# A change to a kernel

A Trainium2 kernel in Tile. Each change is traced through the code before it is run; then its result is given, and at the end why.

## The inputs

From the reference program:

~~~python
D_MODEL = 1024
BATCH = 1
SEQ = 256
DEPTH = 1
D_MIX = D_MODEL
D_SSM = D_MIX // 2
D_ATTN = D_MIX - D_SSM
SSM_GROUP = 16
N_SSM_GROUPS = D_SSM // SSM_GROUP
SSM_STATE = 64
DT_MIN = 1e-3
DT_MAX = 1e-1
HEAD_DIM = 64
N_HEADS = D_ATTN // HEAD_DIM
MOBA_BLOCK = 256
MOBA_TOPK = 3
Q_CHUNK = 16
D_FF = -(-8 * D_MODEL // (3 * 256)) * 256
RMS_EPS = 1e-6
kernel_name = "hybrid_s5_moba_block"
_first_inputs = setup_inputs
_narrow_inputs = setup_inputs
~~~

The reference program's inputs, by name, type and shape:

~~~text
x: float32 [1, 256, 1024]
g_pre_mix: float32 [1, 1024]
w_in: float32 [1, 1024, 2048]
ssm_a_re: float32 [1, 32, 64]
ssm_a_im: float32 [1, 32, 64]
ssm_log_dt: float32 [1, 32]
ssm_b_re: float32 [1, 32, 64, 16]
ssm_b_im: float32 [1, 32, 64, 16]
ssm_c_re: float32 [1, 32, 16, 64]
ssm_c_im: float32 [1, 32, 16, 64]
ssm_d: float32 [1, 32, 16]
w_glu: float32 [1, 512, 512]
b_glu: float32 [1, 512]
g_ssm_out: float32 [1, 512]
g_attn_out: float32 [1, 512]
w_out: float32 [1, 1024, 1024]
g_post_mix: float32 [1, 1024]
g_pre_ffn: float32 [1, 1024]
w_gate: float32 [1, 1024, 2816]
w_up: float32 [1, 1024, 2816]
w_down: float32 [1, 2816, 1024]
g_post_ffn: float32 [1, 1024]
~~~

## The kernel

This version passes the check below. Parts that the changes do not touch are left out, as marked.

~~~python
import math
from contextlib import ExitStack
import concourse.bass as bass
import concourse.tile as tile
from concourse import mybir
from concourse.masks import make_identity
from concourse._compat import with_exitstack
F32 = mybir.dt.float32
F32R = mybir.dt.float32r
I32 = mybir.dt.int32
AF = mybir.ActivationFunctionType
ALU = mybir.AluOpType
AX = mybir.AxisListType
P = 128
D = 1024
DH = 512
S = 256
NT = 2
NK = D // P
NH = 8
HD = 64
DFF = 2816
NG = DFF // 256
GP = 16
T4 = 4
NC = S // T4
EPS = 1e-6
RND = 12582912.0
NEG = -1.0e30
def _f32_parts(v, bits):
    parts = []
    for b in bits:
        e = math.floor(math.log2(abs(v))) + 1
        q = 2.0 ** (b - e)
        p = math.floor(v * q) / q
        parts.append(p)
        v -= p
    return parts + [v]
TWO_PI = _f32_parts(2.0 * math.pi, (11, 11))
TWO_PI[2] = 2.0 * math.pi - TWO_PI[0] - TWO_PI[1]
LN2 = [0.693145751953125, math.log(2.0) - 0.693145751953125]
@with_exitstack
def hybrid_layer_kernel(
    ctx: ExitStack,
    tc: tile.TileContext,
# ... lines 46 to 48 left out
    dbg=lambda name, ap: None,
):
    nc = tc.nc
    const = ctx.enter_context(tc.tile_pool(name="const", bufs=1))
    ring = ctx.enter_context(tc.tile_pool(name="ring", bufs=1))
    act = ctx.enter_context(tc.tile_pool(name="act", bufs=1))
    work = ctx.enter_context(tc.tile_pool(name="work", bufs=2))
    small = ctx.enter_context(tc.tile_pool(name="small", bufs=2))
    mixer = ExitStack()
    ssm = mixer.enter_context(tc.tile_pool(name="ssm", bufs=1))
    ps_a = ctx.enter_context(tc.tile_pool(name="ps_a", bufs=4, space=bass.MemoryType.PSUM))
    ps_w = ctx.enter_context(tc.tile_pool(name="ps_w", bufs=4, space=bass.MemoryType.PSUM))
    def bank(pool, name):
        return pool.tile([P, 512], F32, name=name, tag="b")
# ... lines 63 to 76 left out
        gs = slice(256 * g, 256 * (g + 1))
# ... lines 78 to 80 left out
    class Weights:
        def __init__(self, ahead):
            self.ahead, self.ready, self.made = ahead, {}, 0
        def make(self, n):
            while self.made < min(n, len(pieces)):
                src, nk = pieces[self.made]
                halves = []
                for h in range(2):
                    ks = slice(h * nk // 2, (h + 1) * nk // 2)
                    v = dict(k=nk // 2)
                    raw = ring.tile([P, 1024], F32, name="raw", tag="raw", bufs=3)
                    hi = ring.tile([P, 1024], F32R, name="w_hi", tag="w_hi", bufs=5)
                    lo = ring.tile([P, 1024], F32R, name="w_lo", tag="w_lo", bufs=5)
                    nc.sync.dma_start(out=raw.rearrange("p (k n) -> p k n", **v), in_=src[:, ks])
                    nc.scalar.copy(out=hi, in_=raw)
                    nc.vector.tensor_tensor(out=lo, in0=raw, in1=hi.bitcast(F32), op=ALU.subtract)
                    halves.append((hi.rearrange("p (k n) -> p k n", **v), lo.rearrange("p (k n) -> p k n", **v)))
                self.ready[self.made] = halves
                self.made += 1
        def get(self, i):
            self.make(i + 1 + self.ahead)
            per = []
            for hi, lo in self.ready.pop(i):
                per += [(hi[:, k], lo[:, k]) for k in range(hi.shape[1])]
            return per
    W = Weights(2)
    def split_out(hi, lo, src):
        nc.scalar.copy(out=hi, in_=src)
        nc.vector.tensor_tensor(out=lo, in0=src, in1=hi.bitcast(F32), op=ALU.subtract)
    def mm3(acc, lhs, rhs, start, stop):
        (ah, al), (bh, bl) = lhs, rhs
        nc.tensor.matmul(out=acc, lhsT=ah, rhs=bh, start=start, stop=False)
        nc.tensor.matmul(out=acc, lhsT=ah, rhs=bl, start=False, stop=False)
        nc.tensor.matmul(out=acc, lhsT=al, rhs=bh, start=False, stop=stop)
    x_v = x[0].rearrange("(t c j) d -> t j c d", t=NT, j=T4)
    out_v = out[0].rearrange("(t c j) d -> t j c d", t=NT, j=T4)
    x_sb = [act.tile([P, D], F32, name=f"x{t}") for t in range(NT)]
    for t in range(NT):
        for j in range(T4):
            (nc.sync if j % 2 == 0 else nc.scalar).dma_start(out=x_sb[t][32 * j:32 * j + 32, :], in_=x_v[t, j])
    par_a = ssm.tile([32, P], F32, name="par_a")
    par_b = ssm.tile([32, P], F32, name="par_b")
    gains = const.tile([32, P], F32, name="gains")
    ldt = ssm.tile([GP, 2], F32, name="ldt")
    nc.gpsimd.memset(gains, 0.0)
    pair = "(gp g) p -> gp (g p)"
    nc.gpsimd.dma_start(out=gains[0:8, :], in_=g_pre_mix[0].rearrange("(k p) -> k p", p=P))
    nc.gpsimd.dma_start(out=gains[8:12, :], in_=g_ssm_out[0].rearrange("(k p) -> k p", p=P))
    nc.gpsimd.dma_start(out=gains[12:16, :], in_=g_attn_out[0].rearrange("(k p) -> k p", p=P))
    nc.gpsimd.dma_start(out=par_a[0:GP, :], in_=ssm_a_re[0].rearrange(pair, g=2))
    nc.gpsimd.dma_start(out=par_a[GP:32, :], in_=ssm_a_im[0].rearrange(pair, g=2))
    nc.gpsimd.dma_start(out=ldt, in_=ssm_log_dt[0].rearrange("(gp g) -> gp g", g=2))
    for j in range(T4):
        nc.gpsimd.dma_start(out=par_b[GP:32, 32 * j:32 * j + 32], in_=ssm_d[0].rearrange(pair, g=2))
    b_nat = ssm.tile([32, 2048], F32, name="b_nat", tag="k8", bufs=4)
    c_nat = ssm.tile([32, 2048], F32, name="c_nat", tag="k8", bufs=4)
    trip = "(gp g) a b -> gp (g a b)"
    nc.gpsimd.dma_start(out=b_nat[0:GP, :], in_=ssm_b_re[0].rearrange(trip, g=2))
    nc.gpsimd.dma_start(out=b_nat[GP:32, :], in_=ssm_b_im[0].rearrange(trip, g=2))
    for row, c in ((0, ssm_c_re), (GP, ssm_c_im)):
        for g in range(2):
            nc.gpsimd.dma_start(out=c_nat[row:row + GP].rearrange("r (h g p) -> r g h p", h=16, g=2)[:, g],
                                in_=c[0].rearrange("(gp g) h p -> g gp h p", g=2)[g])
    ident = const.tile([P, P], F32, name="ident")
    make_identity(nc, ident)
    W.make(2)
    mask = const.tile([P, 2 * P], F32, name="mask")
    nc.gpsimd.memset(mask, 0.0)
    for j in range(T4):
        m = mask[32 * j:32 * j + 32, P:]
        nc.gpsimd.affine_select(out=m, in_=m, pattern=[[-1, T4], [-T4, 32]], compare_op=ALU.is_ge, fill=NEG,
                                base=j, channel_multiplier=T4)
    b_glu_sb = const.tile([P, DH], F32, name="b_glu_sb")
    nc.gpsimd.dma_start(out=b_glu_sb, in_=b_glu.broadcast_to([P, DH]))
    def rsqrt_mean(ssq, n, tag):
        v = small.tile([P, 1], F32, name="rs_v", tag=tag + "v")
        y = small.tile([P, 1], F32, name="rs_y", tag=tag + "y")
        q = small.tile([P, 1], F32, name="rs_q", tag=tag + "q")
        nc.vector.tensor_scalar(out=v, in0=ssq, scalar1=1.0 / n, scalar2=EPS, op0=ALU.mult, op1=ALU.add)
        nc.vector.tensor_scalar(out=y.bitcast(I32), in0=v.bitcast(I32), scalar1=1, scalar2=None,
                                op0=ALU.arith_shift_right)
        nc.vector.tensor_scalar(out=y.bitcast(I32), in0=y.bitcast(I32), scalar1=-1, scalar2=0x5F3759DF,
                                op0=ALU.mult, op1=ALU.add)
        for _ in range(3):
            nc.vector.tensor_tensor(out=q, in0=y, in1=y, op=ALU.mult)
            nc.vector.scalar_tensor_tensor(out=q, in0=q, scalar=-0.5, in1=v, op0=ALU.mult, op1=ALU.mult)
            nc.vector.scalar_tensor_tensor(out=y, in0=q, scalar=1.5, in1=y, op0=ALU.add, op1=ALU.mult)
        return y
    def transposed(src, t, dst_hi, dst_lo, nkt, gain=None):
        for k0 in range(0, nkt, 4):
            n = min(4, nkt - k0)
            tp = bank(ps_w, "tp")
            for i in range(n):
                nc.tensor.transpose(out=tp[:, 128 * i:128 * (i + 1)],
                                    in_=src[:, 128 * (k0 + i):128 * (k0 + i + 1)], identity=ident)
            if gain is None:
                v = tp[:, :128 * n].rearrange("p (k t) -> p k t", k=n)
                split_out(dst_hi[:, k0:k0 + n, 128 * t:128 * (t + 1)], dst_lo[:, k0:k0 + n, 128 * t:128 * (t + 1)], v)
            else:
                for i in range(n):
                    g = gain[:, k0 + i:k0 + i + 1]
                    hi = dst_hi[:, k0 + i, 128 * t:128 * (t + 1)]
                    lo = dst_lo[:, k0 + i, 128 * t:128 * (t + 1)]
                    v = tp[:, 128 * i:128 * (i + 1)]
                    nc.scalar.activation(out=hi, in_=v, func=AF.Copy, scale=g)
                    nc.vector.scalar_tensor_tensor(out=lo, in0=v, scalar=g, in1=hi.bitcast(F32),
                                                   op0=ALU.mult, op1=ALU.subtract)
    def sumsq(src, tag, n):
        s = small.tile([P, 1], F32, name="ssq", tag=tag)
        junk = ssm.tile([P, D], F32, name="junk", tag="k4", bufs=8)
        nc.scalar.activation(out=junk[:, :n], in_=src, func=AF.Square, accum_out=s)
        return s
    gt = bank(ps_w, "gt")
    nc.tensor.transpose(out=gt[:, 64:96], in_=gains, identity=ident[0:32, 0:32])
    nc.vector.tensor_copy(out=par_b[0:GP, :].rearrange("g (a p) -> g a p", a=2),
                          in_=ldt.unsqueeze(2).broadcast_to([GP, 2, 64]))
    nc.tensor.transpose(out=gt[:, 0:32], in_=par_a, identity=ident[0:32, 0:32])
    nc.tensor.transpose(out=gt[:, 32:64], in_=par_b, identity=ident[0:32, 0:32])
    par = const.tile([P, 96], F32, name="par")
    nc.vector.tensor_copy(out=par, in_=gt[:, 0:96])
    a_re, a_im, l_dt, d_sk = (par[:, 16 * i:16 * (i + 1)] for i in range(4))
    gain_pre, gain_ssm, gain_att = par[:, 64:72], par[:, 72:76], par[:, 76:80]
    dbg("par", par)
    xt_hi = act.tile([P, NK, S], F32R, name="xt_hi", tag="xt_hi")
    xt_lo = act.tile([P, NK, S], F32R, name="xt_lo", tag="xt_lo")
    for t in range(NT):
        r = rsqrt_mean(sumsq(x_sb[t], "ss0", D), D, "r0")
        xs = ssm.tile([P, D], F32, name="xs", tag="k4", bufs=8)
        nc.vector.tensor_scalar(out=xs, in0=x_sb[t], scalar1=r, scalar2=None, op0=ALU.mult)
        transposed(xs, t, xt_hi, xt_lo, NK, gain_pre)
    dbg("xt_hi", xt_hi.bitcast(F32)); dbg("xt_lo", xt_lo.bitcast(F32))
    def xs_pair(k, t):
        s = slice(128 * t, 128 * (t + 1))
        return xt_hi[:, k, s], xt_lo[:, k, s]
    def sm(name):
        return ssm.tile([P, GP], F32, name=name)
    def tt(out, a, b, op, eng=None):
        (eng or nc.vector).tensor_tensor(out=out, in0=a, in1=b, op=op)
    def stt(out, a, s, b, op0, op1):
        nc.vector.scalar_tensor_tensor(out=out, in0=a, scalar=s, in1=b, op0=op0, op1=op1)
    def ts(out, a, s1, s2, op0, op1):
        nc.vector.tensor_scalar(out=out, in0=a, scalar1=s1, scalar2=s2, op0=op0, op1=op1)
    half_pi = const.tile([P, 1], F32, name="half_pi")
    nc.vector.memset(half_pi, math.pi / 2)
    def exp_exact(out, src, n):
        a, k, r = sm(n + "a"), sm(n + "k"), sm(n + "r")
        ki = ssm.tile([P, GP], I32, name=n + "i")
# ... lines 228 to 255 left out
    lam_r = ssm.tile([P, T4, GP], F32, name="lam_r")
    lam_i = ssm.tile([P, T4, GP], F32, name="lam_i")
    tt(lam_r[:, 0], mag, cos_a, ALU.mult)
    tt(lam_i[:, 0], mag, sin_a, ALU.mult)
    def cmul(zr, zi, ar, ai, br, bi):
        tt(tmp, ar, br, ALU.mult)
        tt(tmp2, ai, bi, ALU.mult)
        tt(zr, tmp, tmp2, ALU.subtract)
        tt(tmp, ar, bi, ALU.mult)
        tt(tmp2, ai, br, ALU.mult)
        tt(zi, tmp, tmp2, ALU.add)
    for k, (i, j) in ((1, (0, 0)), (2, (1, 0)), (3, (1, 1))):
        cmul(lam_r[:, k], lam_i[:, k], lam_r[:, i], lam_i[:, i], lam_r[:, j], lam_i[:, j])
    lam_rn = ssm.tile([P, T4, GP], F32, name="lam_rn")
    lam_in = ssm.tile([P, T4, GP], F32, name="lam_in")
    ts(lam_rn, lam_r, -1.0, None, ALU.mult, ALU.bypass)
    ts(lam_in, lam_i, -1.0, None, ALU.mult, ALU.bypass)
    cf_r = ssm.tile([P, T4, GP], F32, name="cf_r")
    cf_i = ssm.tile([P, T4, GP], F32, name="cf_i")
# ... lines 275 to 284 left out
    tt(c_r, tmp, den, ALU.mult)
    tt(tmp, lam_i[:, 0], a_re, ALU.mult)
    tt(tmp2, nr, a_im, ALU.mult)
    tt(tmp, tmp, tmp2, ALU.subtract)
    tt(c_i, tmp, den, ALU.mult)
    for k in range(3):
        cmul(cf_r[:, 2 - k], cf_i[:, 2 - k], lam_r[:, k], lam_i[:, k], c_r, c_i)
    mag4 = sm("mag4")
    tt(mag4, mag, mag, ALU.mult)
    tt(mag4, mag4, mag4, ALU.mult)
    decay = ssm.tile([P, GP, NC], F32, name="decay")
    nc.gpsimd.tensor_copy(out=decay, in_=mag4.unsqueeze(2).broadcast_to([P, GP, NC]))
    nc.gpsimd.memset(decay[:, :, 0:1], 0.0)
    fr, fh = sm("fr"), sm("fh")
    ts(fr, red, 0.5 / math.pi, None, ALU.mult, ALU.bypass)
    ts(fh, fr, 3072.0, 3072.0, ALU.add, ALU.subtract)
    tt(fr, fr, fh, ALU.subtract)
    c4i = ssm.tile([P, NC], I32, name="c4i")
    c4 = ssm.tile([P, NC], F32, name="c4")
    nc.gpsimd.iota(c4i, pattern=[[T4, NC]], base=0, channel_multiplier=0)
    nc.vector.tensor_copy(out=c4, in_=c4i)
    pha = ssm.tile([P, GP, NC], F32, name="pha", tag="k4", bufs=8)
    phb = ssm.tile([P, GP, NC], F32, name="phb", tag="k4", bufs=8)
    phc = ssm.tile([P, GP, NC], F32, name="phc", tag="k4", bufs=8)
    c4b = c4.unsqueeze(1).broadcast_to([P, GP, NC])
    tt(pha, c4b, fh.unsqueeze(2).broadcast_to([P, GP, NC]), ALU.mult, nc.gpsimd)
    tt(phb, c4b, fr.unsqueeze(2).broadcast_to([P, GP, NC]), ALU.mult, nc.gpsimd)
    tt(phc, pha, phb, ALU.add, nc.gpsimd)
    ts(phc, phc, RND, RND, ALU.add, ALU.subtract)
    tt(pha, pha, phc, ALU.subtract)
    tt(pha, pha, phb, ALU.add)
    rot_c = ssm.tile([P, GP, NC], F32, name="rot_c")
    rot_s = ssm.tile([P, GP, NC], F32, name="rot_s")
    nc.scalar.activation(out=rot_s, in_=pha, func=AF.Sin, scale=2.0 * math.pi * (1.0 - 1e-7))
    nc.scalar.activation(out=phb, in_=pha, func=AF.Abs)
    nc.scalar.activation(out=rot_c, in_=phb, func=AF.Sin, scale=-2.0 * math.pi, bias=half_pi)
    b_ps, c_ps = bank(ps_w, "b_ps"), bank(ps_w, "c_ps")
    for h in range(16):
        nc.tensor.transpose(out=b_ps[:, 32 * h:32 * h + 32],
                            in_=b_nat.rearrange("r (q h) -> r h q", h=16)[:, h, :], identity=ident[0:32, 0:32])
    for h in range(16):
        nc.tensor.transpose(out=c_ps[:, 32 * h:32 * h + 32],
                            in_=c_nat[:, 128 * h:128 * (h + 1)], identity=ident[0:32, 0:32])
    b_sb = work.tile([P, 2, GP, 16], F32, name="b_sb", tag="k2", bufs=5)
    c_sb = work.tile([P, 2, GP, 16], F32, name="c_sb", tag="k2", bufs=5)
    nc.scalar.copy(out=b_sb, in_=b_ps.rearrange("p (h r g) -> p r g h", h=16, r=2))
    nc.scalar.copy(out=c_sb, in_=c_ps.rearrange("p (h r g) -> p r g h", h=16, r=2))
    bp_r = ssm.tile([P, GP, T4, 2, 16], F32, name="bp_r", tag="k8", bufs=4)
    bp_i = ssm.tile([P, GP, T4, 2, 16], F32, name="bp_i", tag="k8", bufs=4)
    cm_r = ssm.tile([P, GP, T4 + 1, 2, 16], F32, name="cm_r")
    cm_i = ssm.tile([P, GP, T4 + 1, 2, 16], F32, name="cm_i")
    for tl in (bp_r, bp_i, cm_r, cm_i):
        nc.gpsimd.memset(tl, 0.0)
    def expand(eng, m, wr, wi, zr, zi, op_r, op_i, t1, t2):
        shp = [P, T4, GP, 16]
        wide = lambda w: w.unsqueeze(3).broadcast_to(shp)
        mat = lambda n: m[:, n].unsqueeze(1).broadcast_to(shp)
        for (n1, w1), (n2, w2), z, op in (((0, wr), (1, wi), zr, op_r), ((0, wi), (1, wr), zi, op_i)):
            tt(t1, mat(n1), wide(w1), ALU.mult, eng)
            tt(t2, mat(n2), wide(w2), ALU.mult, eng)
            for g in range(2):
                hs = slice(64 * g, 64 * (g + 1))
                tt(z[hs, :, :, g, :].rearrange("p g j h -> p j g h"), t1[hs], t2[hs], op, eng)
    big = [P, T4, GP, 16]
    vt1 = ssm.tile(big, F32, name="vt1", tag="k4", bufs=8)
    vt2 = ssm.tile(big, F32, name="vt2", tag="k4", bufs=8)
    pt1 = ssm.tile(big, F32, name="pt1", tag="k4", bufs=8)
    pt2 = ssm.tile(big, F32, name="pt2", tag="k4", bufs=8)
# ... lines 353 to 356 left out
        nc.scalar.copy(out=cm_r[hs, :, 0, g, :], in_=c_sb[hs, 0])
        nc.scalar.mul(out=cm_i[hs, :, 0, g, :], in_=c_sb[hs, 1], mul=-1.0)
    dbg("bp_r", bp_r); dbg("cm_r", cm_r); dbg("cm_i", cm_i); dbg("rot_c", rot_c); dbg("rot_s", rot_s)
    bm_r = ssm.tile([P, GP, P], F32, name="bm_r", tag="k8", bufs=4)
    bm_i = ssm.tile([P, GP, P], F32, name="bm_i", tag="k8", bufs=4)
    for src, dst in ((bp_r, bm_r), (bp_i, bm_i)):
        for q in range(4):
            tp = bank(ps_w, "tp")
            for i in range(4):
                nc.tensor.transpose(out=tp[:, 128 * i:128 * (i + 1)],
                                    in_=src[:, 4 * q + i].rearrange("p j g h -> p (j g h)"), identity=ident)
            nc.scalar.copy(out=dst[:, 4 * q:4 * q + 4], in_=tp.rearrange("p (g q) -> p g q", g=4))
    toep = ssm.tile([P, GP, T4, 32], F32, name="toep")
    nc.gpsimd.memset(toep, 0.0)
    diag = ssm.tile([32, 4, 32], F32, name="diag")
    for q in range(4):
        kp = bank(ps_w, "kp")
        kv = kp[0:32].rearrange("a (g i h) -> a g i h", g=4, i=T4)
        for i in range(4):
            gp = 4 * q + i
            o = kp[0:32, 128 * i:128 * (i + 1)]
            for n, (b, c) in enumerate(((bp_r, cm_r), (bp_i, cm_i))):
                nc.tensor.matmul(out=o, lhsT=b[:, gp, 3].rearrange("p g h -> p (g h)"),
                                 rhs=c[:, gp, 0:4].rearrange("p k g h -> p (k g h)"),
                                 start=(i == 0 and n == 0), stop=(i == 3 and n == 1))
        tt(diag, ident[0:32, 0:32].unsqueeze(1).broadcast_to([32, 4, 32]),
           d_sk[0:32, 4 * q:4 * q + 4].unsqueeze(2).broadcast_to([32, 4, 32]), ALU.mult, nc.gpsimd)
        tt(kv[:, :, 0], kv[:, :, 0], diag, ALU.add)
        for j in range(T4):
            o = toep[32 * j:32 * j + 32, 4 * q:4 * q + 4, j:T4, :]
            if j % 2 == 0:
                nc.scalar.copy(out=o, in_=kv[:, :, 0:T4 - j])
            else:
                nc.vector.tensor_copy(out=o, in_=kv[:, :, 0:T4 - j])
    dbg("toep", toep); dbg("bm_r", bm_r); dbg("bm_i", bm_i)
    u_ps = [bank(ps_a, "u_ps") for _ in range(NT)]
    for hk in range(2):
        w = W.get(hk)
        for t in range(NT):
            for i in range(4):
                k = 4 * hk + i
                mm3(u_ps[t], xs_pair(k, t), w[i], k == 0, k == NK - 1)
    u_t = ssm.tile([P, NT, GP, 32], F32, name="u_t")
    for t in range(NT):
        nc.vector.transpose(out=u_t[:, t].rearrange("p g c -> p (g c)"), in_=u_ps[t])
    dbg("u_t", u_t)
    z_act = ssm.tile([P, NT, GP, 32], F32, name="z_act", tag="k4", bufs=8)
    HG = GP // 2
    k4 = lambda n: ssm.tile([P, GP, NC], F32, name=n, tag="k4", bufs=8)
    yr, yi, t1, t2, t3, t4 = (k4(n) for n in ("yr", "yi", "t1", "t2", "t3", "t4"))
    pv = lambda t: t.rearrange("p (g c) -> p g c", c=NC)
    fl = lambda t: t.rearrange("p g c -> p (g c)")
    for hf in range(2):
        gs = slice(HG * hf, HG * (hf + 1))
        s_r, s_i = bank(ps_w, "s_r"), bank(ps_w, "s_i")
        for i in range(HG):
            gp = HG * hf + i
            for sp, bm in ((s_r, bm_r), (s_i, bm_i)):
                nc.tensor.matmul(out=sp[:, NC * i:NC * (i + 1)], lhsT=bm[:, gp], rhs=u_t[:, :, gp, :],
# ... lines 416 to 423 left out
        for y in (yr, yi):
            nc.vector.tensor_tensor_scan(out=fl(y[:, gs]), data0=fl(decay[:, gs]), data1=fl(y[:, gs]), initial=0.0,
                                         op0=ALU.mult, op1=ALU.add)
        tt(t1[:, gs], yr[:, gs], rc, ALU.mult)
        tt(t2[:, gs], yi[:, gs], rs, ALU.mult)
        tt(t3[:, gs], yr[:, gs], rs, ALU.mult, nc.gpsimd)
        tt(t4[:, gs], yi[:, gs], rc, ALU.mult, nc.gpsimd)
        tt(t1[:, gs], t1[:, gs], t2[:, gs], ALU.subtract)
        tt(t3[:, gs], t3[:, gs], t4[:, gs], ALU.add, nc.gpsimd)
        yp = bank(ps_w, "yp")
        for i in range(HG):
            gp = HG * hf + i
            o = yp[:, NC * i:NC * (i + 1)]
            nc.tensor.matmul(out=o, lhsT=toep[:, gp].rearrange("p i h -> p (i h)"), rhs=u_t[:, :, gp, :],
                             start=(i == 0), stop=False)
            for n, (cm, xx) in enumerate(((cm_r, t1), (cm_i, t3))):
                nc.tensor.matmul(out=o[:, 1:], lhsT=cm[:, gp, 1:].rearrange("p k g h -> p (k g h)"),
                                 rhs=xx[:, gp, 0:NC - 1], start=False, stop=(i == HG - 1 and n == 1))
        nc.scalar.activation(out=z_act[:, :, gs, :].rearrange("p t g c -> p g t c"),
                             in_=yp.rearrange("p (g t c) -> p g t c", g=HG, t=NT), func=AF.Gelu_apprx_tanh)
    y_sb = [work.tile([P, DH], F32, name=f"y{t}", tag="k2", bufs=5) for t in range(NT)]
    for t in range(NT):
        nc.vector.transpose(out=y_sb[t], in_=z_act[:, t].rearrange("p g c -> p (g c)"))
        dbg(f"y{t}", y_sb[t])
    qk = ssm.tile([P, 2, 4, S], F32, name="qk", tag="k8", bufs=4)
    for sec in range(2):
        acc = [bank(ps_a, "qk_ps") for _ in range(2)]
# ... lines 451 to 458 left out
        for i in range(2):
# ... lines 460 to 462 left out
            else:
                nc.scalar.copy(out=qk[:, sec, 2 * i:2 * i + 2], in_=v)
    v_ps = [bank(ps_a, "v_ps") for _ in range(NT)]
    for hk in range(2):
        w = W.get(6 + hk)
        for t in range(NT):
            for i in range(4):
                k = 4 * hk + i
                mm3(v_ps[t], xs_pair(k, t), w[i], k == 0, k == NK - 1)
    v_sb = ssm.tile([P, NT, NH, HD], F32, name="v_sb", tag="k4", bufs=8)
    for t in range(NT):
        nc.scalar.copy(out=v_sb[:, t], in_=v_ps[t].rearrange("p (h d) -> p h d", h=NH))
    mix_hi = ssm.tile([P, NK, S], F32R, name="mix_hi", tag="k8", bufs=4)
    mix_lo = ssm.tile([P, NK, S], F32R, name="mix_lo", tag="k8", bufs=4)
    def into_mix(y, t, k0, gain, ssq_n, scale, tag):
        r = rsqrt_mean(sumsq(y, "ss" + tag, DH), ssq_n, "r" + tag)
        ys = work.tile([P, DH], F32, name="ys", tag="k2", bufs=5)
        nc.vector.tensor_scalar(out=ys, in0=y, scalar1=r, scalar2=scale, op0=ALU.mult, op1=ALU.mult)
        transposed(ys, t, mix_hi[:, k0:k0 + 4], mix_lo[:, k0:k0 + 4], 4, gain)
    for t in range(NT):
        nk = P * (t + 1)
        per = 512 // nk
        sc = ssm.tile([P, NH, nk], F32, name="sc", tag="k4" if t == 0 else "k8", bufs=8 if t == 0 else 4)
        mx = small.tile([P, NH], F32, name="mx")
        sm_ = small.tile([P, NH], F32, name="sum")
        for h0 in range(0, NH, 2 * per):
            sp = [bank(ps_w, "sp") for _ in range(2)]
            for i in range(2 * per):
                h = h0 + i
                rows = slice(HD * (h % 2), HD * (h % 2 + 1))
                nc.tensor.matmul(out=sp[h % 2][:, nk * (i // 2):nk * (i // 2 + 1)],
# ... lines 494 to 501 left out
        for h in range(NH):
            nc.scalar.activation(out=sc[:, h], in_=sc[:, h], func=AF.Exp, scale=HD ** -0.5,
                                 bias=mx[:, h:h + 1], accum_out=sm_[:, h:h + 1])
        pt = ssm.tile([P, NH, t + 1, P], F32, name="pt", tag="k4" if t == 0 else "k8", bufs=8 if t == 0 else 4)
        for h0 in range(0, NH, per):
            tp = bank(ps_w, "tp")
            for i in range(4):
                h, kt = h0 + i // (t + 1), i % (t + 1)
                nc.tensor.transpose(out=tp[:, P * i:P * (i + 1)], in_=sc[:, h, P * kt:P * (kt + 1)], identity=ident)
            dst = pt[:, h0:h0 + per].rearrange("p h k q -> p (h k q)")
            (nc.scalar.copy if (h0 // per) % 2 else nc.vector.tensor_copy)(out=dst, in_=tp)
        av = bank(ps_w, "av")
        for h in range(NH):
            for kt in range(t + 1):
                nc.tensor.matmul(out=av[:, HD * h:HD * (h + 1)], lhsT=pt[:, h, kt], rhs=v_sb[:, kt, h],
                                 start=(h == 0 and kt == 0), stop=(h == NH - 1 and kt == t))
        nc.vector.reciprocal(out=sm_, in_=sm_)
        at = work.tile([P, NH, HD], F32, name="at", tag="k2", bufs=5)
        tt(at, av.rearrange("p (h d) -> p h d", h=NH), sm_.unsqueeze(2).broadcast_to([P, NH, HD]), ALU.mult)
        dbg(f"at{t}", at)
        into_mix(at.rearrange("p h d -> p (h d)"), t, 4, gain_att, DH, 1.0, "a")
    yt_hi = ssm.tile([P, 4, S], F32R, name="yt_hi", tag="k4", bufs=8)
    yt_lo = ssm.tile([P, 4, S], F32R, name="yt_lo", tag="k4", bufs=8)
# ... lines 525 to 527 left out
    for t in range(NT):
        zp = bank(ps_w, "zp")
        for k in range(4):
            ts_ = slice(P * t, P * (t + 1))
            mm3(zp, (yt_hi[:, k, ts_], yt_lo[:, k, ts_]), w[k], k == 0, k == 3)
        zs = work.tile([P, DH], F32, name="zs", tag="k2", bufs=5)
        tt(zs, zp, b_glu_sb, ALU.add)
        nc.scalar.activation(out=zs, in_=zs, func=AF.Tanh, scale=0.5)
        stt(zs, zs, 1.0, y_sb[t], ALU.add, ALU.mult)
        into_mix(zs, t, 0, gain_ssm, 4.0 * DH, 0.5, "s")
    dbg("mix_hi", mix_hi.bitcast(F32)); dbg("mix_lo", mix_lo.bitcast(F32))
    g_rows = ssm.tile([P, 2, D], F32, name="g_rows", tag="k8", bufs=4)
    g_mix_sb, g_ffn_sb = g_rows[:, 0], g_rows[:, 1]
    nc.gpsimd.dma_start(out=g_mix_sb, in_=g_post_mix.broadcast_to([P, D]))
    nc.gpsimd.dma_start(out=g_ffn_sb, in_=g_pre_ffn.broadcast_to([P, D]))
    acc = [[bank(ps_a, "o_ps") for _ in range(2)] for _ in range(NT)]
    for half in (0, 1):
        w = W.get(9 + 2 * half) + W.get(10 + 2 * half)
        for t in range(NT):
            for i in range(4):
                k = 4 * (1 - half) + i
                ts_ = slice(P * t, P * (t + 1))
                for n in range(2):
                    wn = tuple(p[:, 512 * n:512 * (n + 1)] for p in w[i])
                    mm3(acc[t][n], (mix_hi[:, k, ts_], mix_lo[:, k, ts_]), wn,
                        half == 0 and i == 0, half == 1 and i == 3)
    def residual(t, gain, tag):
        s2 = small.tile([P, 2], F32, name="s2", tag="s2" + tag)
        for n in range(2):
            junk = work.tile([P, 512], F32, name="junk2", tag="k2", bufs=5)
            nc.scalar.activation(out=junk, in_=acc[t][n], func=AF.Square, accum_out=s2[:, n:n + 1])
        nc.vector.tensor_tensor(out=s2[:, 0:1], in0=s2[:, 0:1], in1=s2[:, 1:2], op=ALU.add)
        r = rsqrt_mean(s2[:, 0:1], D, "r" + tag)
        for n in range(2):
            ns = slice(512 * n, 512 * (n + 1))
            m = work.tile([P, 512], F32, name="m", tag="k2", bufs=5)
            nc.vector.scalar_tensor_tensor(out=m, in0=acc[t][n], scalar=r, in1=gain[:, ns], op0=ALU.mult, op1=ALU.mult)
            nc.vector.tensor_tensor(out=x_sb[t][:, ns], in0=x_sb[t][:, ns], in1=m, op=ALU.add)
    xt_hi = act.tile([P, NK, S], F32R, name="xt_hi", tag="xt_hi")
    xt_lo = act.tile([P, NK, S], F32R, name="xt_lo", tag="xt_lo")
    for t in range(NT):
        residual(t, g_mix_sb, "m")
        r = rsqrt_mean(sumsq(x_sb[t], "ss1", D), D, "r1")
        xs = ssm.tile([P, D], F32, name="xs", tag="k4", bufs=8)
        nc.vector.scalar_tensor_tensor(out=xs, in0=x_sb[t], scalar=r, in1=g_ffn_sb, op0=ALU.mult, op1=ALU.mult)
        transposed(xs, t, xt_hi, xt_lo, NK)
    dbg("x1", x_sb[0]); dbg("h2", xt_hi.bitcast(F32))
    mixer.close()
    ffn = ctx.enter_context(tc.tile_pool(name="ffn", bufs=1))
    g_out_sb = ffn.tile([P, D], F32, name="g_out_sb")
    nc.scalar.dma_start(out=g_out_sb, in_=g_post_ffn.broadcast_to([P, D]))
    acc = [[bank(ps_a, "f_ps") for _ in range(2)] for _ in range(NT)]
    late = []
    def down():
        fh, fl, w, first, last = late.pop(0)
        for t in range(NT):
            ts_ = slice(P * t, P * (t + 1))
            for n in range(2):
                wn = tuple(p[:, 512 * n:512 * (n + 1)] for p in w)
                mm3(acc[t][n], (fh[:, ts_], fl[:, ts_]), wn, first, last)
    for g in range(NG):
        wg, wu, wd = W.get(13 + 3 * g), W.get(14 + 3 * g), W.get(15 + 3 * g)
        for b in range(2):
# ... lines 591 to 596 left out
            f = ffn.tile([P, S], F32, name="f", bufs=2)
            fh = ffn.tile([P, S], F32R, name="fh", tag="fh", bufs=3)
            fl = ffn.tile([P, S], F32R, name="fl", tag="fl", bufs=3)
# ... lines 600 to 610 left out
_INS = ['x', 'g_pre_mix', 'w_in', 'ssm_a_re', 'ssm_a_im', 'ssm_log_dt', 'ssm_b_re', 'ssm_b_im',
        'ssm_c_re', 'ssm_c_im', 'ssm_d', 'w_glu', 'b_glu', 'g_ssm_out', 'g_attn_out', 'w_out',
        'g_post_mix', 'g_pre_ffn', 'w_gate', 'w_up', 'w_down', 'g_post_ffn']
def kernel(**inputs):
# ... lines 615 to 621 left out
    for name in _INS:
        a = _np.ascontiguousarray(inputs[name])
        arrays[f"in_{name}_dram"] = a
        args.append(nc.dram_tensor(f"in_{name}_dram", a.shape, _mybir.dt.from_np(a.dtype), kind="ExternalInput").ap())
    args.append(nc.dram_tensor("out_0_dram", (1, S, D), F32, kind="ExternalOutput").ap())
# ... lines 627 to 631 left out
~~~

## The check

Each version is built for the chip and then run in the instruction-level simulator with its race detector on. The run must end, and the outputs must be finite and agree with the reference within bounds. A version can fail by a data race, a semaphore race, a deadlock, NaN or inf, wrong values, a read of memory that it has not written, or a refusal by the build. The simulator fills memory that was never written with NaN and refuses most reads of bytes that still belong to an earlier tile. Tile gives a tile its slot at its first write; tiles of one tag take their slots in the order in which the code first writes them, while other ready work may be reordered; a deadlock over slots is found when the kernel is built.

## Change 1, to the kernel above

~~~diff
--- before.py
+++ after.py
@@ -115,35 +115,36 @@
     x_v = x[0].rearrange("(t c j) d -> t j c d", t=NT, j=T4)
     out_v = out[0].rearrange("(t c j) d -> t j c d", t=NT, j=T4)
     x_sb = [act.tile([P, D], F32, name=f"x{t}") for t in range(NT)]
-    for t in range(NT):
-        for j in range(T4):
-            (nc.sync if j % 2 == 0 else nc.scalar).dma_start(out=x_sb[t][32 * j:32 * j + 32, :], in_=x_v[t, j])
     par_a = ssm.tile([32, P], F32, name="par_a")
     par_b = ssm.tile([32, P], F32, name="par_b")
-    gains = const.tile([32, P], F32, name="gains")
+    gains = ssm.tile([32, P], F32, name="gains")
+    gains2 = ssm.tile([32, P], F32, name="gains2")
     ldt = ssm.tile([GP, 2], F32, name="ldt")
-    nc.gpsimd.memset(gains, 0.0)
-    pair = "(gp g) p -> gp (g p)"
-    nc.gpsimd.dma_start(out=gains[0:8, :], in_=g_pre_mix[0].rearrange("(k p) -> k p", p=P))
-    nc.gpsimd.dma_start(out=gains[8:12, :], in_=g_ssm_out[0].rearrange("(k p) -> k p", p=P))
-    nc.gpsimd.dma_start(out=gains[12:16, :], in_=g_attn_out[0].rearrange("(k p) -> k p", p=P))
-    nc.gpsimd.dma_start(out=par_a[0:GP, :], in_=ssm_a_re[0].rearrange(pair, g=2))
-    nc.gpsimd.dma_start(out=par_a[GP:32, :], in_=ssm_a_im[0].rearrange(pair, g=2))
-    nc.gpsimd.dma_start(out=ldt, in_=ssm_log_dt[0].rearrange("(gp g) -> gp g", g=2))
-    for j in range(T4):
-        nc.gpsimd.dma_start(out=par_b[GP:32, 32 * j:32 * j + 32], in_=ssm_d[0].rearrange(pair, g=2))
     b_nat = ssm.tile([32, 2048], F32, name="b_nat", tag="k8", bufs=4)
     c_nat = ssm.tile([32, 2048], F32, name="c_nat", tag="k8", bufs=4)
+    pair = "(gp g) p -> gp (g p)"
     trip = "(gp g) a b -> gp (g a b)"
-    nc.gpsimd.dma_start(out=b_nat[0:GP, :], in_=ssm_b_re[0].rearrange(trip, g=2))
-    nc.gpsimd.dma_start(out=b_nat[GP:32, :], in_=ssm_b_im[0].rearrange(trip, g=2))
-    for row, c in ((0, ssm_c_re), (GP, ssm_c_im)):
-        for g in range(2):
-            nc.gpsimd.dma_start(out=c_nat[row:row + GP].rearrange("r (h g p) -> r g h p", h=16, g=2)[:, g],
-                                in_=c[0].rearrange("(gp g) h p -> g gp h p", g=2)[g])
+    nc.vector.memset(gains, 0.0)
+    nc.vector.memset(gains2, 0.0)
+    nc.sync.dma_start(out=x_sb[0], in_=x_v[0])
+    nc.scalar.dma_start(out=gains[0:8, :], in_=g_pre_mix[0].rearrange("(k p) -> k p", p=P))
+    nc.scalar.dma_start(out=par_a[0:GP, :], in_=ssm_a_re[0].rearrange(pair, g=2))
+    nc.scalar.dma_start(out=par_a[GP:32, :], in_=ssm_a_im[0].rearrange(pair, g=2))
+    nc.scalar.dma_start(out=ldt, in_=ssm_log_dt[0].rearrange("(gp g) -> gp g", g=2))
+    nc.scalar.dma_start(out=par_b[GP:32, :],
+                        in_=ssm_d[0].rearrange(pair, g=2).unsqueeze(1).broadcast_to([GP, T4, 32]))
+    nc.sync.dma_start(out=x_sb[1], in_=x_v[1])
+    for row, m in ((0, ssm_b_re), (GP, ssm_b_im)):
+        nc.scalar.dma_start(out=b_nat[row:row + GP], in_=m[0].rearrange(trip, g=2))
     ident = const.tile([P, P], F32, name="ident")
     make_identity(nc, ident)
     W.make(2)
+    for row, m in ((0, ssm_c_re), (GP, ssm_c_im)):
+        for g in range(2):
+            nc.scalar.dma_start(out=c_nat[row:row + GP].rearrange("r (h g p) -> r g h p", h=16, g=2)[:, g],
+                                in_=m[0].rearrange("(gp g) h p -> g gp h p", g=2)[g])
+    nc.scalar.dma_start(out=gains2[0:4, :], in_=g_ssm_out[0].rearrange("(k p) -> k p", p=P))
+    nc.scalar.dma_start(out=gains2[4:8, :], in_=g_attn_out[0].rearrange("(k p) -> k p", p=P))
     mask = const.tile([P, 2 * P], F32, name="mask")
     nc.gpsimd.memset(mask, 0.0)
     for j in range(T4):
@@ -151,7 +152,8 @@
         nc.gpsimd.affine_select(out=m, in_=m, pattern=[[-1, T4], [-T4, 32]], compare_op=ALU.is_ge, fill=NEG,
                                 base=j, channel_multiplier=T4)
     b_glu_sb = const.tile([P, DH], F32, name="b_glu_sb")
-    nc.gpsimd.dma_start(out=b_glu_sb, in_=b_glu.broadcast_to([P, DH]))
+    nc.scalar.dma_start(out=b_glu_sb, in_=b_glu.broadcast_to([P, DH]))
+    RS = -1.0 / 8192.0
     def rsqrt_mean(ssq, n, tag):
         v = small.tile([P, 1], F32, name="rs_v", tag=tag + "v")
         y = small.tile([P, 1], F32, name="rs_y", tag=tag + "y")
@@ -161,18 +163,24 @@
                                 op0=ALU.arith_shift_right)
         nc.vector.tensor_scalar(out=y.bitcast(I32), in0=y.bitcast(I32), scalar1=-1, scalar2=0x5F3759DF,
                                 op0=ALU.mult, op1=ALU.add)
-        for _ in range(3):
-            nc.vector.tensor_tensor(out=q, in0=y, in1=y, op=ALU.mult)
-            nc.vector.scalar_tensor_tensor(out=q, in0=q, scalar=-0.5, in1=v, op0=ALU.mult, op1=ALU.mult)
-            nc.vector.scalar_tensor_tensor(out=y, in0=q, scalar=1.5, in1=y, op0=ALU.add, op1=ALU.mult)
+        for c in (3.0, 12.0, 768.0):
+            nc.vector.scalar_tensor_tensor(out=q, in0=y, scalar=v, in1=y, op0=ALU.mult, op1=ALU.mult)
+            nc.vector.scalar_tensor_tensor(out=y, in0=q, scalar=-c, in1=y, op0=ALU.add, op1=ALU.mult)
         return y
-    def transposed(src, t, dst_hi, dst_lo, nkt, gain=None):
+    def diagonal(r, scale, tag):
+        d = small.tile([P, P], F32, name="dg", tag="dg")
+        nc.vector.tensor_scalar(out=d, in0=ident, scalar1=r, scalar2=scale, op0=ALU.mult, op1=ALU.mult)
+        return d
+    def transposed(src, t, dst_hi, dst_lo, nkt, gain=None, diag=None):
         for k0 in range(0, nkt, 4):
             n = min(4, nkt - k0)
             tp = bank(ps_w, "tp")
             for i in range(n):
-                nc.tensor.transpose(out=tp[:, 128 * i:128 * (i + 1)],
-                                    in_=src[:, 128 * (k0 + i):128 * (k0 + i + 1)], identity=ident)
+                o, a = tp[:, 128 * i:128 * (i + 1)], src[:, 128 * (k0 + i):128 * (k0 + i + 1)]
+                if diag is None:
+                    nc.tensor.transpose(out=o, in_=a, identity=ident)
+                else:
+                    nc.tensor.matmul(out=o, lhsT=a, rhs=diag, start=(i == 0), stop=(i == n - 1))
             if gain is None:
                 v = tp[:, :128 * n].rearrange("p (k t) -> p k t", k=n)
                 split_out(dst_hi[:, k0:k0 + n, 128 * t:128 * (t + 1)], dst_lo[:, k0:k0 + n, 128 * t:128 * (t + 1)], v)
@@ -190,24 +198,24 @@
         junk = ssm.tile([P, D], F32, name="junk", tag="k4", bufs=8)
         nc.scalar.activation(out=junk[:, :n], in_=src, func=AF.Square, accum_out=s)
         return s
+    par = const.tile([P, 80], F32, name="par")
+    a_re, a_im, l_dt, d_sk = (par[:, 16 * i:16 * (i + 1)] for i in range(4))
+    gain_pre, gain_ssm, gain_att = par[:, 64:72], par[:, 72:76], par[:, 76:80]
     gt = bank(ps_w, "gt")
-    nc.tensor.transpose(out=gt[:, 64:96], in_=gains, identity=ident[0:32, 0:32])
+    nc.tensor.transpose(out=gt[:, 0:32], in_=gains, identity=ident[0:32, 0:32])
+    nc.vector.tensor_copy(out=gain_pre, in_=gt[:, 0:8])
     nc.vector.tensor_copy(out=par_b[0:GP, :].rearrange("g (a p) -> g a p", a=2),
                           in_=ldt.unsqueeze(2).broadcast_to([GP, 2, 64]))
+    gt = bank(ps_w, "gt")
     nc.tensor.transpose(out=gt[:, 0:32], in_=par_a, identity=ident[0:32, 0:32])
     nc.tensor.transpose(out=gt[:, 32:64], in_=par_b, identity=ident[0:32, 0:32])
-    par = const.tile([P, 96], F32, name="par")
-    nc.vector.tensor_copy(out=par, in_=gt[:, 0:96])
-    a_re, a_im, l_dt, d_sk = (par[:, 16 * i:16 * (i + 1)] for i in range(4))
-    gain_pre, gain_ssm, gain_att = par[:, 64:72], par[:, 72:76], par[:, 76:80]
+    nc.vector.tensor_copy(out=par[:, 0:64], in_=gt[:, 0:64])
     dbg("par", par)
     xt_hi = act.tile([P, NK, S], F32R, name="xt_hi", tag="xt_hi")
     xt_lo = act.tile([P, NK, S], F32R, name="xt_lo", tag="xt_lo")
     for t in range(NT):
         r = rsqrt_mean(sumsq(x_sb[t], "ss0", D), D, "r0")
-        xs = ssm.tile([P, D], F32, name="xs", tag="k4", bufs=8)
-        nc.vector.tensor_scalar(out=xs, in0=x_sb[t], scalar1=r, scalar2=None, op0=ALU.mult)
-        transposed(xs, t, xt_hi, xt_lo, NK, gain_pre)
+        transposed(x_sb[t], t, xt_hi, xt_lo, NK, gain_pre, diagonal(r, RS, "0"))
     dbg("xt_hi", xt_hi.bitcast(F32)); dbg("xt_lo", xt_lo.bitcast(F32))
     def xs_pair(k, t):
         s = slice(128 * t, 128 * (t + 1))
@@ -293,7 +301,7 @@
     tt(mag4, mag, mag, ALU.mult)
     tt(mag4, mag4, mag4, ALU.mult)
     decay = ssm.tile([P, GP, NC], F32, name="decay")
-    nc.gpsimd.tensor_copy(out=decay, in_=mag4.unsqueeze(2).broadcast_to([P, GP, NC]))
+    nc.scalar.copy(out=decay, in_=mag4.unsqueeze(2).broadcast_to([P, GP, NC]))
     nc.gpsimd.memset(decay[:, :, 0:1], 0.0)
     fr, fh = sm("fr"), sm("fh")
     ts(fr, red, 0.5 / math.pi, None, ALU.mult, ALU.bypass)
@@ -310,9 +318,9 @@
     tt(pha, c4b, fh.unsqueeze(2).broadcast_to([P, GP, NC]), ALU.mult, nc.gpsimd)
     tt(phb, c4b, fr.unsqueeze(2).broadcast_to([P, GP, NC]), ALU.mult, nc.gpsimd)
     tt(phc, pha, phb, ALU.add, nc.gpsimd)
-    ts(phc, phc, RND, RND, ALU.add, ALU.subtract)
-    tt(pha, pha, phc, ALU.subtract)
-    tt(pha, pha, phb, ALU.add)
+    nc.gpsimd.tensor_scalar(out=phc, in0=phc, scalar1=RND, scalar2=RND, op0=ALU.add, op1=ALU.subtract)
+    tt(pha, pha, phc, ALU.subtract, nc.gpsimd)
+    tt(pha, pha, phb, ALU.add, nc.gpsimd)
     rot_c = ssm.tile([P, GP, NC], F32, name="rot_c")
     rot_s = ssm.tile([P, GP, NC], F32, name="rot_s")
     nc.scalar.activation(out=rot_s, in_=pha, func=AF.Sin, scale=2.0 * math.pi * (1.0 - 1e-7))
@@ -367,11 +375,10 @@
                                     in_=src[:, 4 * q + i].rearrange("p j g h -> p (j g h)"), identity=ident)
             nc.scalar.copy(out=dst[:, 4 * q:4 * q + 4], in_=tp.rearrange("p (g q) -> p g q", g=4))
     toep = ssm.tile([P, GP, T4, 32], F32, name="toep")
-    nc.gpsimd.memset(toep, 0.0)
-    diag = ssm.tile([32, 4, 32], F32, name="diag")
+    nc.gpsimd.memset(toep[32:64], 0.0)
+    nc.gpsimd.memset(toep[64:P], 0.0)
     for q in range(4):
         kp = bank(ps_w, "kp")
-        kv = kp[0:32].rearrange("a (g i h) -> a g i h", g=4, i=T4)
         for i in range(4):
             gp = 4 * q + i
             o = kp[0:32, 128 * i:128 * (i + 1)]
@@ -379,15 +386,9 @@
                 nc.tensor.matmul(out=o, lhsT=b[:, gp, 3].rearrange("p g h -> p (g h)"),
                                  rhs=c[:, gp, 0:4].rearrange("p k g h -> p (k g h)"),
                                  start=(i == 0 and n == 0), stop=(i == 3 and n == 1))
-        tt(diag, ident[0:32, 0:32].unsqueeze(1).broadcast_to([32, 4, 32]),
-           d_sk[0:32, 4 * q:4 * q + 4].unsqueeze(2).broadcast_to([32, 4, 32]), ALU.mult, nc.gpsimd)
-        tt(kv[:, :, 0], kv[:, :, 0], diag, ALU.add)
-        for j in range(T4):
-            o = toep[32 * j:32 * j + 32, 4 * q:4 * q + 4, j:T4, :]
-            if j % 2 == 0:
-                nc.scalar.copy(out=o, in_=kv[:, :, 0:T4 - j])
-            else:
-                nc.vector.tensor_copy(out=o, in_=kv[:, :, 0:T4 - j])
+        nc.scalar.copy(out=toep[0:32, 4 * q:4 * q + 4], in_=kp[0:32].rearrange("a (g i h) -> a g i h", g=4, i=T4))
+    for j in range(1, T4):
+        nc.scalar.dma_start(out=toep[32 * j:32 * j + 32, :, j:T4, :], in_=toep[0:32, :, 0:T4 - j, :])
     dbg("toep", toep); dbg("bm_r", bm_r); dbg("bm_i", bm_i)
     u_ps = [bank(ps_a, "u_ps") for _ in range(NT)]
     for hk in range(2):
@@ -400,6 +401,9 @@
     for t in range(NT):
         nc.vector.transpose(out=u_t[:, t].rearrange("p g c -> p (g c)"), in_=u_ps[t])
     dbg("u_t", u_t)
+    du = ssm.tile([P, NT, GP, 32], F32, name="du", tag="k4", bufs=8)
+    for t in range(NT):
+        tt(du[:, t], u_t[:, t], d_sk.unsqueeze(2).broadcast_to([P, GP, 32]), ALU.mult, nc.gpsimd)
     z_act = ssm.tile([P, NT, GP, 32], F32, name="z_act", tag="k4", bufs=8)
     HG = GP // 2
     k4 = lambda n: ssm.tile([P, GP, NC], F32, name=n, tag="k4", bufs=8)
@@ -431,11 +435,13 @@
         tt(t1[:, gs], t1[:, gs], t2[:, gs], ALU.subtract)
         tt(t3[:, gs], t3[:, gs], t4[:, gs], ALU.add, nc.gpsimd)
         yp = bank(ps_w, "yp")
+        nc.tensor.matmul(out=yp, lhsT=ident, rhs=du[:, :, gs, :].rearrange("p t g c -> p g t c"),
+                         start=True, stop=False)
         for i in range(HG):
             gp = HG * hf + i
             o = yp[:, NC * i:NC * (i + 1)]
             nc.tensor.matmul(out=o, lhsT=toep[:, gp].rearrange("p i h -> p (i h)"), rhs=u_t[:, :, gp, :],
-                             start=(i == 0), stop=False)
+                             start=False, stop=False)
             for n, (cm, xx) in enumerate(((cm_r, t1), (cm_i, t3))):
                 nc.tensor.matmul(out=o[:, 1:], lhsT=cm[:, gp, 1:].rearrange("p k g h -> p (k g h)"),
                                  rhs=xx[:, gp, 0:NC - 1], start=False, stop=(i == HG - 1 and n == 1))
@@ -476,9 +482,7 @@
     mix_lo = ssm.tile([P, NK, S], F32R, name="mix_lo", tag="k8", bufs=4)
     def into_mix(y, t, k0, gain, ssq_n, scale, tag):
         r = rsqrt_mean(sumsq(y, "ss" + tag, DH), ssq_n, "r" + tag)
-        ys = work.tile([P, DH], F32, name="ys", tag="k2", bufs=5)
-        nc.vector.tensor_scalar(out=ys, in0=y, scalar1=r, scalar2=scale, op0=ALU.mult, op1=ALU.mult)
-        transposed(ys, t, mix_hi[:, k0:k0 + 4], mix_lo[:, k0:k0 + 4], 4, gain)
+        transposed(y, t, mix_hi[:, k0:k0 + 4], mix_lo[:, k0:k0 + 4], 4, gain, diagonal(r, scale * RS, tag))
     for t in range(NT):
         nk = P * (t + 1)
         per = 512 // nk
@@ -509,7 +513,7 @@
                 h, kt = h0 + i // (t + 1), i % (t + 1)
                 nc.tensor.transpose(out=tp[:, P * i:P * (i + 1)], in_=sc[:, h, P * kt:P * (kt + 1)], identity=ident)
             dst = pt[:, h0:h0 + per].rearrange("p h k q -> p (h k q)")
-            (nc.scalar.copy if (h0 // per) % 2 else nc.vector.tensor_copy)(out=dst, in_=tp)
+            nc.scalar.copy(out=dst, in_=tp)
         av = bank(ps_w, "av")
         for h in range(NH):
             for kt in range(t + 1):
@@ -538,26 +542,29 @@
     dbg("mix_hi", mix_hi.bitcast(F32)); dbg("mix_lo", mix_lo.bitcast(F32))
     g_rows = ssm.tile([P, 2, D], F32, name="g_rows", tag="k8", bufs=4)
     g_mix_sb, g_ffn_sb = g_rows[:, 0], g_rows[:, 1]
-    nc.gpsimd.dma_start(out=g_mix_sb, in_=g_post_mix.broadcast_to([P, D]))
-    nc.gpsimd.dma_start(out=g_ffn_sb, in_=g_pre_ffn.broadcast_to([P, D]))
+    nc.scalar.dma_start(out=g_mix_sb, in_=g_post_mix.broadcast_to([P, D]))
+    nc.scalar.dma_start(out=g_ffn_sb, in_=g_pre_ffn.broadcast_to([P, D]))
     acc = [[bank(ps_a, "o_ps") for _ in range(2)] for _ in range(NT)]
     for half in (0, 1):
         w = W.get(9 + 2 * half) + W.get(10 + 2 * half)
         for t in range(NT):
-            for i in range(4):
-                k = 4 * (1 - half) + i
-                ts_ = slice(P * t, P * (t + 1))
-                for n in range(2):
+            ts_ = slice(P * t, P * (t + 1))
+            for n in range(2):
+                for i in range(4):
+                    k = 4 * (1 - half) + i
                     wn = tuple(p[:, 512 * n:512 * (n + 1)] for p in w[i])
                     mm3(acc[t][n], (mix_hi[:, k, ts_], mix_lo[:, k, ts_]), wn,
                         half == 0 and i == 0, half == 1 and i == 3)
-    def residual(t, gain, tag):
+    def sumsq2(halves, tag):
         s2 = small.tile([P, 2], F32, name="s2", tag="s2" + tag)
         for n in range(2):
             junk = work.tile([P, 512], F32, name="junk2", tag="k2", bufs=5)
-            nc.scalar.activation(out=junk, in_=acc[t][n], func=AF.Square, accum_out=s2[:, n:n + 1])
+            nc.scalar.activation(out=junk, in_=halves[n], func=AF.Square, accum_out=s2[:, n:n + 1])
         nc.vector.tensor_tensor(out=s2[:, 0:1], in0=s2[:, 0:1], in1=s2[:, 1:2], op=ALU.add)
-        r = rsqrt_mean(s2[:, 0:1], D, "r" + tag)
+        return s2[:, 0:1]
+    def residual(t, gain, tag):
+        r = rsqrt_mean(sumsq2(acc[t], tag), D, "r" + tag)
+        nc.vector.tensor_scalar(out=r, in0=r, scalar1=RS, scalar2=None, op0=ALU.mult)
         for n in range(2):
             ns = slice(512 * n, 512 * (n + 1))
             m = work.tile([P, 512], F32, name="m", tag="k2", bufs=5)
@@ -566,11 +573,16 @@
     xt_hi = act.tile([P, NK, S], F32R, name="xt_hi", tag="xt_hi")
     xt_lo = act.tile([P, NK, S], F32R, name="xt_lo", tag="xt_lo")
     for t in range(NT):
-        residual(t, g_mix_sb, "m")
-        r = rsqrt_mean(sumsq(x_sb[t], "ss1", D), D, "r1")
-        xs = ssm.tile([P, D], F32, name="xs", tag="k4", bufs=8)
-        nc.vector.scalar_tensor_tensor(out=xs, in0=x_sb[t], scalar=r, in1=g_ffn_sb, op0=ALU.mult, op1=ALU.mult)
-        transposed(xs, t, xt_hi, xt_lo, NK)
+        with tc.high_priority(2500):
+            residual(t, g_mix_sb, "m")
+            xg = ssm.tile([P, D], F32, name="xg", tag="k4", bufs=8)
+            xh = [x_sb[t][:, 512 * n:512 * (n + 1)] for n in range(2)]
+            ssq = sumsq2(xh, "x")
+            for n in range(2):
+                ns = slice(512 * n, 512 * (n + 1))
+                nc.vector.tensor_tensor(out=xg[:, ns], in0=xh[n], in1=g_ffn_sb[:, ns], op=ALU.mult)
+            r = rsqrt_mean(ssq, D, "r1")
+            transposed(xg, t, xt_hi, xt_lo, NK, None, diagonal(r, RS, "1"))
     dbg("x1", x_sb[0]); dbg("h2", xt_hi.bitcast(F32))
     mixer.close()
     ffn = ctx.enter_context(tc.tile_pool(name="ffn", bufs=1))
~~~

### Trace

1. The diff, hunk by hunk.
   - Load hunk: `x_sb[t]` is loaded by one DMA per t. `gains` moves from `const` to `ssm`, and `gains2` is new. Loads move from gpsimd to the scalar queue, `c_nat` loads come after `W.make(2)`, and `gains2[0:4]`, `gains2[4:8]` take the two output gains.
   - `b_glu_sb` moves to scalar, and `RS` is new.
   - `rsqrt_mean`: constants 3, 12, 768, two instructions per trip. New `diagonal` uses tag `dg`. `transposed` gains `diag`.
   - Parameters: `par` shrinks to 80 columns, with two `gt` banks and two copies.
   - The prologue `xs` is replaced by a diagonal matmul.
   - `decay` is copied on scalar, and the `phc`/`pha` steps move to gpsimd.
   - `toep`: one copy per q, three shifting DMAs, and `diag` is removed.
   - `du` (tag `k4`) is new, and `yp` gets a leading full-bank matmul.
   - `into_mix` loses `ys`. The `pt` copy is all scalar.
   - Output projection: gain-row loads move, loops are reordered; `residual` changes, and `sumsq2`, `xg` and `high_priority` are new.

2. x load. `x_v[0]` is [4, 32, 1024] and the destination is [128, 1024]: 131072 elements each. In row order, row 32j+c receives (j, c), as in the eight former DMAs. The destination partition is dim 0 alone. `par_b[GP:32, :]` is [16, 128] against [16, 4, 32], 2048 each, and column 32j+h receives d[gp, h], as before. Whether the builder wants equal ranks is not shown, and the Trainium skill does not say. No printed line establishes a refusal.

3. `rsqrt_mean` arithmetic. Let N be a Newton iterate, y(1.5 - 0.5vy²), so (vy² - 3)y = -2N. Trip 1 gives -2N1. Trip 2: q = 4vN1², q - 12 = 4(vN1² - 3), times -2N1 gives -8·(-2N2) = 16N2. Trip 3: q = 256vN2², minus 768, times 16N2 gives 4096·(-2N3) = -8192N3. `RS = -1.0 / 8192.0` restores N3. The callers multiply by it: `diagonal(r, RS, "0")`, `scale * RS`, `residual`'s in-place multiply, and `diagonal(r, RS, "1")`. The values are right.

4. Diagonal matmul. out = a.T @ diag(r) gives a[tok, d]·r[tok] at [d, tok], which is a scaled transpose. `start=(i == 0)` clears the bank's bits. Matmuls i = 1, 2, 3 write other columns with clear bits and overwrite, which matches the Trainium skill's page "PSUM — Partial Sum Buffer". Both operands are F32 in SBUF. `dg` has 2 slots of 512 bytes, each read by a bounded number of matmuls and then released. No problem is found.

5. Parameter hunk: who writes each column of `par`? Its slices are `a_re`..`d_sk` at 0:64, `gain_pre` at 64:72, `gain_ssm` at 72:76 and `gain_att` at 76:80. The writes are `nc.vector.tensor_copy(out=gain_pre, in_=gt[:, 0:8])`, covering 64:72, and `nc.vector.tensor_copy(out=par[:, 0:64], in_=gt[:, 0:64])`, covering 0:64. Together that is 0:72. Formerly `nc.vector.tensor_copy(out=par, in_=gt[:, 0:96])` covered everything, because `gains` rows 8:16 held both output gains.

6. Are columns 72:80 written elsewhere? They would have to come from `gains2`. Its occurrences are the tile call, `nc.vector.memset(gains2, 0.0)`, and DMAs into rows 0:4 and 4:8. No transpose takes `gains2`, and no copy has `gain_ssm`, `gain_att` or `par[:, 72:80]` as output. Lines left out are not altered by the diff, so they cannot name a tile that did not exist before it. They also had no need to write `par`, which one copy filled. `par` sits in `const` with its own name as tag, and nothing memsets it. So 8 columns on 128 partitions, 32 bytes each, are never written.

7. Are they read? In attention, t = 0: `into_mix(..., t, 4, gain_att, DH, 1.0, "a")` calls `transposed(..., gain, diag)`, where `g = gain[:, k0 + i:k0 + i + 1]` is `par[:, 76:77]` for i = 0. It is then used by `nc.scalar.activation(out=hi, in_=v, func=AF.Copy, scale=g)` and by the vector `scalar_tensor_tensor` with `scalar=g`. The middle trip i = 2 reads column 78 and the last reads 79. The GLU part reads 72 to 75 in the same way. No branch avoids these reads. Every schedule meets a read of memory never written, whose fill is NaN and which would then spread through `mix_hi`.

8. `gain_pre` for the prologue: `gt[:, 0:8]` comes from `gains` rows 0:8, after the memset and its DMA. This one is written before its read. The two `gt` banks are separate tiles from four `ps_w` slots, and both are short-lived.

9. `toep`. Partitions 0:32 are fully written by four copies (q = 0..3, all 4 of i). Rows 32:128 are zeroed by two memsets. For j = 3, rows 96:128 get i = 3 from source i = 0; shapes are [32, 16, 1, 32] on both sides. The source rows 0:32 and destination rows do not overlap. Tile orders these accesses.

10. `du` and `yp`. `u_t` partition 32j+h meets `d_sk[32j+h, gp]`, the proper channel weight for every j. The leading matmul writes 8·2·32 = 512 fp32 columns, one bank, with `start=True`. All bits are then set, so the later `start=False` matmuls accumulate. The former diagonal added the same term through `toep` at lag 0. The sums agree.

11. `k4` slots: might `du` make the ring too full? Live together are `du`, `z_act`, `yr`, `yi`, `t1` to `t4`: 8 tiles on 8 slots. `du` ends at the second `yp`, before `v_sb` or `sc` need a slot through anything it waits for. Earlier `vt1`..`pt2` readers do not depend on `du`. No cycle shows. `k2` loses `ys`, so it is lighter.

12. `c_nat` after `W.make(2)`: four raw halves on 3 slots, and the fourth waits on the scalar copy and vector subtract of the first, neither of which needs `c_nat`. `b_nat` is still written before `c_nat` in tag order.

13. Output projection: each `acc[t][n]` is its own bank. Start falls at half 0, i 0 and stop at half 1, i 3, per n. The reorder leaves each group whole. `xg` times gain, then diag(r), equals the former product. Space: `ssm` gains `gains` and `gains2` and drops `diag`, `small` gains 1024 bytes and `const` loses 576. The full total cannot be formed because allocations are left out.

14. Weighing. The certain fault is that `par[:, 72:80]` is unwritten and is read as the gain of `into_mix` on every schedule, first for `gain_att` or `gain_ssm`, whichever the scheduler reaches. NaN would be the consequence, while the read of unwritten bytes comes first. A builder refusal over DMA ranks is only possible. The forecast is a failure by a read of memory never written.

Verdict before the run: it reads memory that it has not written, or goes out of bounds (chance of passing: 3 in 100).

### Result

The version read memory that it had not written, or went out of bounds.

~~~text
RuntimeError: Attempt to read data for sbuf tensor par_150 (id: 30) accessed memory that's uninitialized
~~~

## Trying a fix

Steps 5 to 7 found it: `par_150` is the simulator's name for the tile `par`, whose columns 72:80 nobody writes while `gain_att` and `gain_ssm` read them. The message's 150 and id 30 only label the tensor. A repair must transpose `gains2` and copy eight columns.

~~~diff
--- before.py
+++ after.py
@@ -479,4 +479,7 @@
     for t in range(NT):
         nc.scalar.copy(out=v_sb[:, t], in_=v_ps[t].rearrange("p (h d) -> p h d", h=NH))
+    gt = bank(ps_w, "gt")
+    nc.tensor.transpose(out=gt[:, 0:32], in_=gains2, identity=ident[0:32, 0:32])
+    nc.vector.tensor_copy(out=par[:, 72:80], in_=gt[:, 0:8])
     mix_hi = ssm.tile([P, NK, S], F32R, name="mix_hi", tag="k8", bufs=4)
     mix_lo = ssm.tile([P, NK, S], F32R, name="mix_lo", tag="k8", bufs=4)
~~~

Rows 0:4 and 4:8 of `gains2` land in columns 72:76 and 76:80, before either `into_mix` call in the code; the memset covers rows 8:32. One more short-lived `ps_w` bank is taken, waiting only for loads and the vector copy, so no slot cycle shows. SBUF totals stay unchanged. The failing version already got through the build; a fault in the later residual or gate part might still have been hidden. Chance of passing: 90 in 100.

The patched version passed the check.

The run confirms that filling columns 72:80 ends the refusal of the read; the patched version was not run on a chip. The patch cures the fault, keeps the change and gives up one `ps_w` slot for a moment. "A repair must transpose `gains2`" is too strict: both gains could instead go into `gains[8:16]`, with `gt[:, 0:16]` copied. "Waiting only for loads and the vector copy" omits `ident`, the memset of `gains2` and the release of the slot by its earlier tile.

## Why change 1 failed

The check and the message give the rule: a version can fail by a read of memory that was never written, and this read was refused. Before the change, one copy, `in_=gt[:, 0:96]`, filled all of `par`, so each named view had its writer. The message names no instruction; the read is likely the first `gain_att` scale in attention at t = 0.

A chip would be harmed (not run): by the code the gains never reach `par`, so the mixer would be scaled by leftover bytes.

The trace in hindsight. Steps 5 to 7 decided it, and they hold.

The recount agrees for the factors -2, 16 and -8192 in step 3, 8·2·32 = 512 columns in step 10, eight tiles on eight `k4` slots in step 11, and 512 + 64 = 576 bytes in step 13. Step 11 is wrong that `k2` is lighter: it loses four `ys`, but `sumsq2(xh, "x")` adds two `junk2` for each t, four in all, so the tag serves as many tiles as before. Step 13 does not list that in `small` the tag `s2x` comes with that call and `ss1`, in the printed lines, goes with the removed `sumsq`, two slots each; the net of the two depends on how slots are padded.

Step 2 left open whether the builder takes the DMAs of unequal rank. The patched version keeps them, so that doubt is settled for build and simulator. It also settles that the space fits, though the sum of step 13 could not be formed. Step 6 argued about left-out lines from the absence of the new tile before the diff; the message bears this out.

To carry over. When one copy that filled a whole tile is split into partial copies, list the columns each copy writes against every view of the tile that is read, and check that each newly loaded source tile has a reader.
